# A change to a kernel

A Trainium2 kernel in Tile. Each change is traced through the code before it is run; then its result is given, and at the end why.

## The inputs

From the reference program:

~~~python
D_MODEL = 1024
BATCH = 1
SEQ = 1024
DEPTH = 1
MIX_WIDTH = D_MODEL
MLA_WIDTH = MIX_WIDTH // 2
RET_WIDTH = MIX_WIDTH - MLA_WIDTH
MLA_HEADS = 4
MLA_NOPE_DIM = 128
MLA_ROPE_DIM = 64
MLA_QK_DIM = MLA_NOPE_DIM + MLA_ROPE_DIM
MLA_V_DIM = MLA_WIDTH // MLA_HEADS
MLA_Q_RANK = 256
MLA_KV_RANK = 128
Q_BLOCK = 128
RET_HEADS = 4
RET_HEAD_DIM = RET_WIDTH // RET_HEADS
RET_CHUNK = 128
MEM_TOKENS = 256
CROSS_HEADS = 4
CROSS_HEAD_DIM = D_MODEL // CROSS_HEADS
N_GROUPS = 4
EXPERTS_PER_GROUP = 8
N_EXPERTS = N_GROUPS * EXPERTS_PER_GROUP
TOP_K = 2
EXPERT_FF = 256
ROPE_BASE = 10000.0
EPS = 1e-6
NEG_INF = -1e30
IN_SPLITS = (MLA_Q_RANK, MLA_KV_RANK, MLA_ROPE_DIM, RET_WIDTH, RET_WIDTH, RET_WIDTH, RET_WIDTH)
IN_COLS = sum(IN_SPLITS)
kernel_name = 'hybrid_mla_retention_hmoe_block'
~~~

The reference program's inputs, by name, type and shape:

~~~text
x: float32 [1, 1024, 1024]
mem: float32 [1, 256, 1024]
positions: int32 [1, 1024]
attn_norm_g: float32 [1, 1024]
w_in: float32 [1, 1024, 2496]
mla_q_norm_g: float32 [1, 256]
mla_w_uq: float32 [1, 256, 768]
mla_kv_norm_g: float32 [1, 128]
mla_w_ukv: float32 [1, 128, 1024]
mla_q_qk_g: float32 [1, 192]
mla_k_qk_g: float32 [1, 192]
ret_gn_g: float32 [1, 512]
w_out: float32 [1, 1024, 1024]
cross_norm_g: float32 [1, 1024]
mem_norm_g: float32 [1, 1024]
cross_w_q: float32 [1, 1024, 1024]
cross_w_kv: float32 [1, 1024, 2048]
cross_q_qk_g: float32 [1, 256]
cross_k_qk_g: float32 [1, 256]
cross_w_o: float32 [1, 1024, 1024]
moe_norm_g: float32 [1, 1024]
router_w_group: float32 [1, 1024, 4]
router_b_group: float32 [1, 4]
router_w_expert: float32 [1, 1024, 32]
router_b_expert: float32 [1, 32]
expert_w_gate: float32 [1, 32, 1024, 256]
expert_w_up: float32 [1, 32, 1024, 256]
expert_w_down: float32 [1, 32, 256, 1024]
~~~

## The kernel

This version passes the check below. Parts that the changes do not touch are left out, as marked.

~~~python
import math
from contextlib import ExitStack, contextmanager
import numpy as np
import concourse.bass as bass
import concourse.tile as tile
from concourse import mybir
from concourse._compat import with_exitstack
import concourse._compat as _compat
def _quiet(msg, *args, **kwargs):
    pass
_compat.warn_once_per_call_stack = _quiet
_compat.log.warn_once_per_call_stack = _quiet
try:
    bass.log.warn_once_per_call_stack = _quiet
except Exception:
    pass
F32 = mybir.dt.float32
F32R = mybir.dt.float32r
BF = mybir.dt.bfloat16
I32 = mybir.dt.int32
U32 = mybir.dt.uint32
AF = mybir.ActivationFunctionType
OP = mybir.AluOpType
AX = mybir.AxisListType
PSUM = bass.MemoryType.PSUM
DRAM = bass.MemoryType.DRAM
S = 1024
D = 1024
NT = 8
EPS = 1e-6
NE = 32
FF = 256
CAP = 96
ORDER = [8 * g + i for i in range(8) for g in range(4)]
NCHUNK = -(-S // CAP)
NH = 4
WB = 7
RB = 3
PB = 3
NGU = 5
QGU = 4
QD = 5
ND = 5
PGU = 3
PD = 2
NX = 5
WK = 2
XA = 2
RO = 1
EO = 2
OB = 4
YB = 3
HB = 3
TWO_PI = 2.0 * math.pi
C1 = 6.28125
C2 = float(np.float32(int((TWO_PI - C1) * 2 ** 22) / 2 ** 22))
C3 = float(np.float32(TWO_PI - C1 - C2))
MAGIC = 1.5 * 2 ** 23
PI_IN = 3.1415925
def shape_constants():
    lg = np.log(1.0 - 2.0 ** (-5.0 - np.arange(NH)))
    t = np.arange(S, dtype=np.float64) + 1.0
    dk = 128 ** -0.5
    up = np.exp(t[:, None] * lg[None, :])
    dn = np.exp(-t[:, None] * lg[None, :]) * dk
    c = {}
    c["ident"] = np.eye(128, dtype=np.float32)
    j = np.arange(128)
    c["tri"] = (j[:, None] <= j[None, :]).astype(np.float32)
    c["neg"] = np.where(j[None, :] <= j[:, None], 0.0, -1e30).astype(np.float32)
    c["dec"] = np.stack([dn, up], 1).astype(np.float32).reshape(NT, 128, 2 * NH).transpose(1, 0, 2).copy()
    c["tok"] = (np.arange(NT)[None, :] * 128 + j[:, None] - S).astype(np.float32)
    c["iota"] = np.broadcast_to(j[None, :], (128, 128)).astype(np.float32).copy()
    c["slot"] = (S + CAP * (np.arange(NE) // 8)[None, :] + j[:, None]).astype(np.float32)
    half = 64
    f = np.float32(10000.0) ** (-np.arange(half, dtype=np.float32) / np.float32(half))
    c["freq"] = np.broadcast_to(f.astype(np.float32), (128, half)).copy()
    return c
_CONSTS = shape_constants()
_CONST_NAMES = ["ident", "tri", "neg", "dec", "freq", "tok", "iota", "slot"]
class Layer:
    def __init__(self, tc, a, out, dbg=None, stop=None):
        self.tc, self.nc, self.a, self.out, self.dbg, self.stop = tc, tc.nc, a, out, dbg or {}, stop
        self.banks = {}
        self.ob = 1
    def slot(self, shape, dtype=F32, name="t", bufs=2, pool=None, tag=None):
        return (pool or self.P).tile(shape, dtype, name=name, tag=tag or name, bufs=bufs)
    def small(self, shape, name, dtype=F32, bufs=2):
        return self.sm.tile(shape, dtype, name=name, tag=name, bufs=bufs)
    def bank(self, role, n=512):
        pool, bufs = self.banks[role]
        t = pool.tile([128, 512], F32, name="ps_" + role, tag=role, bufs=bufs)
        return t[:, :n]
    @contextmanager
    def psum(self, **banks):
        with self.tc.tile_pool(name="ps_" + "_".join(banks), bufs=1, space=PSUM, reuse_waits="tile") as p:
            old = dict(self.banks)
            self.banks.update({k: (p, n) for k, n in banks.items()})
            yield
            self.banks = old
    def mm3(self, out, sH, sL, mH, mL, start, stop):
        mm = self.nc.tensor.matmul
        mm(out, sH, mH, start=start, stop=False)
        mm(out, sH, mL, start=False, stop=False)
        mm(out, sL, mH, start=False, stop=stop)
    def split(self, H, L, src, scale=None):
        nc = self.nc
        if scale is None:
            nc.scalar.activation(H, src, AF.Copy)
            return nc.vector.tensor_tensor(L, src, H.bitcast(F32), OP.subtract)
        else:
            nc.scalar.activation(H, src, AF.Copy, scale=scale)
            nc.vector.scalar_tensor_tensor(L, src, scale, H.bitcast(F32), OP.mult, OP.subtract)
    def transposes(self, dst, src, n):
        for i in range(n):
            self.nc.tensor.transpose(dst[:, i * 128:(i + 1) * 128], src[:, i * 128:(i + 1) * 128], self.ident)
    def rsqrt(self, out, v):
        sh = list(v.shape)
        e = self.mhalf[:, :1].to_broadcast(sh) if len(sh) == 2 else self.mhalf[:, :1, None].to_broadcast(sh)
        self.nc.gpsimd.tensor_tensor(out, v, e, OP.pow)
    def wpiece(self, srcs, n, gains, name):
        raw = self.wtile().rearrange("p (k n) -> p k n", k=2)
        pool, bufs = self.W
        H = pool.tile([128, 2, 512], F32R, name="wh", tag="wh", bufs=bufs)
        L = pool.tile([128, 2, 512], F32R, name="wl", tag="wl", bufs=bufs)
# ... lines 126 to 136 left out
    def wchunk(self, w, n, gain, nk=8):
        r = []
        for k in range(0, nk, 2):
            ks = [k, k + 1] if k + 1 < nk else [k]
            r += self.wpiece([w(i) for i in ks], n, None if gain is None else [gain[:, i:i + 1] for i in ks], "w")
        return r
    def project(self, out, xt, w, part=slice(None)):
        n = len(w)
        for k in range(n)[part]:
            self.mm3(out, xt[k][0], xt[k][1], w[k][0], w[k][1], k == 0, k == n - 1)
    def after(self, i, earlier, reason):
        self.tc.add_manual_dep(i.ins, earlier.ins.name, mybir.DependencyInfo(
            mybir.DependencyClass.NoSync, mybir.DependencyReason.SCHED_ONLY), reason=reason)
    def dump(self, name, ap):
        if name in self.dbg:
            self.nc.sync.dma_start(self.dbg[name], ap)
    def constants(self):
        nc, a, sm = self.nc, self.a, self.sm
        self.ident = sm.tile([128, 128], F32, name="ident", bufs=1)
        nc.sync.dma_start(self.ident, a["c_ident"])
        self.mhalf = sm.tile([128, 1], F32, name="mhalf", bufs=1)
        nc.gpsimd.memset(self.mhalf, -0.5)
        warm = sm.tile([128, 1], F32, name="warm", bufs=1)
        nc.gpsimd.tensor_tensor(warm, self.mhalf, self.mhalf, OP.mult)
        nc.gpsimd.tensor_tensor(warm, warm, self.mhalf, OP.pow)
        self.gain = {}
        self.load_gain("attn_norm_g", 8)
    def late_constants(self):
        nc, a, sm = self.nc, self.a, self.sm
        self.tri = self.slot([128, 128], F32, "tri", 1)
        nc.sync.dma_start(self.tri, a["c_tri"])
        negf = self.slot([128, 128], name="negf", bufs=1)
        nc.sync.dma_start(negf, a["c_neg"])
        self.negb = sm.tile([128, 128], BF, name="negb", bufs=1)
        nc.vector.tensor_copy(self.negb, negf)
        self.identb = sm.tile([128, 128], BF, name="identb", bufs=1)
        nc.vector.tensor_copy(self.identb, self.ident)
        self.dec = sm.tile([128, NT, 2, NH], F32, name="dec", bufs=1)
# ... lines 175 to 178 left out
    def load_gain(self, name, n):
        t = self.sm.tile([128, n], F32, name=name, bufs=1)
        self.nc.sync.dma_start(t, self.a[name][0].rearrange("(k p) -> p k", p=128))
        self.gain[name] = t
    def pos_tables(self):
        nc, a, sm = self.nc, self.a, self.sm
        pi = sm.tile([128, NT], I32, name="posi", bufs=1)
        nc.sync.dma_start(pi, a["positions"][0].rearrange("(t p) -> p t", p=128))
        pf = sm.tile([128, NT], F32, name="posf", bufs=1)
# ... lines 188 to 213 left out
    def mla_tables(self):
# ... lines 215 to 217 left out
        for name in ("mla_q_qk_g", "mla_k_qk_g"):
# ... lines 219 to 224 left out
            C = self.slot([128, NT, 2, 32], F32, "C" + name, 1, self.PQ)
# ... lines 226 to 231 left out
        self.ggn = sm.tile([128, 1], F32, name="ggn", bufs=1)
        nc.vector.tensor_tensor(self.ggn, gg[0], gg[1], OP.mult)
    def split_T(self, src, m, name, bufs, pool=None):
        H = self.slot([128, 512], F32R, name + "H", bufs, pool)
        L = self.slot([128, 512], F32R, name + "L", bufs, pool)
        self.split(H[:, :m * 128], L[:, :m * 128], src)
        return [(H[:, i * 128:(i + 1) * 128], L[:, i * 128:(i + 1) * 128]) for i in range(m)]
    def to_T(self, src, nblk, name, bufs, role="tr", pool=None):
        xt = []
        for b in range(0, nblk, 4):
            m = min(4, nblk - b)
            tr = self.bank(role)
            self.transposes(tr, src[:, b * 128:(b + m) * 128], m)
            xt += self.split_T(tr[:, :m * 128], m, name, bufs, pool)
        return xt
    def to_T1(self, src, m, name, bufs, vector=False, role="tr"):
        tr = self.bank(role)
        self.transposes(tr, src, m)
        t = self.slot([128, 512], F32, name, bufs)
        if vector:
            self.nc.vector.tensor_copy(t[:, :m * 128], tr[:, :m * 128])
        else:
            self.nc.scalar.activation(t[:, :m * 128], tr[:, :m * 128], AF.Copy)
        return [t[:, i * 128:(i + 1) * 128] for i in range(m)]
    def square(self, acc, src, out):
        self.nc.scalar.activation(out, src, AF.Square, accum_out=acc)
    def inv_rms(self, out, ss, n, tag):
        v = self.small(list(ss.shape), "v_" + tag)
        self.nc.vector.tensor_scalar(v, ss, 1.0 / n, EPS, OP.mult, OP.add)
        self.rsqrt(out, v)
    def wtile(self, name="raw"):
        pool, bufs = self.RW
        return pool.tile([128, 1024], F32, name=name, tag="raw", bufs=bufs)
    def phase_a(self):
        nc, a, sm = self.nc, self.a, self.sm
        x = a["x"][0]
        self.ss1 = sm.tile([128, NT], F32, name="ss1", bufs=1)
        self.ssx = sm.tile([128, NT, 2], F32, name="ssx", bufs=1)
        self.r1 = sm.tile([128, NT], F32, name="r1", bufs=1)
# ... lines 271 to 273 left out
        for tb in range(NT):
# ... lines 275 to 279 left out
            H = self.slot([128, D], F32R, "xT", 2 * NT, self.PP)
            L = self.slot([128, D], F32R, "xT", 2 * NT, self.PP)
# ... lines 282 to 295 left out
        self.css = sm.tile([128, NT, 4], F32, name="css", bufs=1)
        for tb in range(NT):
# ... lines 298 to 306 left out
    def phase_b(self):
        nc, a, sm = self.nc, self.a, self.sm
        w_in = a["w_in"][0]
        r2 = sm.tile([128, NT], F32, name="r2", bufs=1)
        nc.vector.tensor_tensor(r2, self.r1, self.r1, OP.mult)
        vs = sm.tile([128, NT, NH], F32, name="vs", bufs=1)
        nc.vector.tensor_tensor(vs, self.dec[:, :, 0, :], r2[:, :, None].to_broadcast([128, NT, NH]), OP.mult)
        os = sm.tile([128, NT, NH], F32, name="os", bufs=1)
        nc.vector.tensor_tensor(os, self.dec[:, :, 1, :], self.r1[:, :, None].to_broadcast([128, NT, NH]), OP.mult)
        rh = sm.tile([128, NT], F32, name="rh", bufs=1)
        nc.vector.tensor_scalar(rh, self.r1, 0.5, None, OP.mult)
        wc, ps = {}, {}
        def proj(i):
            h, tb = divmod(i, NT)
            if tb == 0:
                wc[h] = self.wchunk(lambda k: w_in[k * 128:(k + 1) * 128, 448:2496].rearrange(
                    "p (g c) -> p g c", g=4)[:, :, h * 128:(h + 1) * 128], 512, self.gain["attn_norm_g"])
            ps[i] = self.bank("pj")
            self.project(ps[i], self.xT[tb], wc[h])
# ... lines 326 to 396 left out
    def rope_mla(self, out, y, tb, name, heads):
        nc = self.nc
        C, Sn = self.rt[name]
        t1 = self.small([128, heads, 2, 32], "rt%d" % heads)
        nc.vector.tensor_tensor(t1, y, C[:, tb, None].to_broadcast([128, heads, 2, 32]), OP.mult)
        for s in range(2):
            nc.vector.tensor_tensor(out[:, :, s], y[:, :, 1 - s], Sn[:, tb, s, None, :].to_broadcast([128, heads, 32]),
                                    OP.mult)
        nc.vector.tensor_tensor(out, out, t1, OP.add)
    def setup_c(self):
        nc, a, sm = self.nc, self.a, self.sm
        self.cs = sm.tile([128, NT, 2], F32, name="cs", bufs=1)
        for i, n in enumerate((256, 128)):
            self.inv_rms(self.cs[:, :, i], self.css[:, :, i], n, "cs")
        self.KN, self.KR, self.V = [], [], []
        self.lat, self.keys = {}, {}
    def kv_latent(self, tb, tr=None):
# ... lines 414 to 428 left out
    def kv_products(self, tb, roles):
# ... lines 430 to 436 left out
        V = self.V[tb // 2]
# ... lines 438 to 451 left out
    def kv_keys(self, tb, more=None):
        nc = self.nc
        kn, krt, f = self.keys.pop(tb)
        KN, KR = self.KN[tb // 2], self.KR[tb // 2]
# ... lines 456 to 469 left out
    def prepare_q(self, tb):
# ... lines 471 to 480 left out
        H, L = [self.slot([128, 256], F32R, "cq" + s, 2, PP) for s in "HL"]
# ... lines 482 to 485 left out
        for i in range(2):
# ... lines 487 to 497 left out
            H, L = [self.slot([128, 3, 128], F32R, "qT" + s, 4, PP) for s in "HL"]
# ... lines 499 to 504 left out
    def phase_c(self):
        nc, a, sm = self.nc, self.a, self.sm
        KN, KR, V = self.KN, self.KR, self.V
        def scores(tb, h, qT, fq):
# ... lines 509 to 534 left out
            P = []
# ... lines 536 to 546 left out
        def values(tb, h, P, po):
            PT = []
# ... lines 549 to 559 left out
        self.sx1 = sm.tile([128, NT, 2], F32, name="sx1", bufs=1)
# ... lines 561 to 564 left out
        for tb in range(NT):
# ... lines 566 to 569 left out
            for h in range(NH):
                P = scores(tb, h, *pre[tb])
# ... lines 572 to 587 left out
    def out_weights(self, k0):
        nc, sm = self.nc, self.sm
        g = None
        if k0:
            g = sm.tile([128, 4], F32, name="go", bufs=1)
            nc.sync.dma_start(g, self.a["ret_gn_g"][0].rearrange("(k p) -> p k", p=128))
        w = self.a["w_out"][0]
        return [self.wchunk(lambda k: w[(k0 + k) * 128:(k0 + k + 1) * 128, c * 512:(c + 1) * 512], 512, g, 4)
                for c in range(2)]
# ... lines 597 to 622 left out
    def phase_d(self):
        nc, sm = self.nc, self.sm
        self.rx1 = sm.tile([128, NT], F32, name="rx1", bufs=1)
        t = self.small([128, NT], "t8")
        nc.vector.tensor_tensor(t, self.sx1[:, :, 0], self.sx1[:, :, 1], OP.add)
        self.inv_rms(self.rx1, t, D, "rx1")
    def phase_e0(self):
# ... lines 630 to 635 left out
        ggc = sm.tile([128, 2], F32, name="ggc", bufs=1)
        nc.vector.tensor_tensor(ggc, gg[0], gg[1], OP.mult)
        self.mT = []
        for m in range(2):
# ... lines 640 to 642 left out
            for i in range(2):
                self.square(sq[:, i:i + 1], mt[:, i * 512:(i + 1) * 512], self.slot([128, 512], name="ckn", pool=self.CK))
            nc.vector.tensor_tensor(sq[:, 2:3], sq[:, 0:1], sq[:, 1:2], OP.add)
            self.inv_rms(sq[:, 3:4], sq[:, 2:3], D, "rm")
# ... lines 647 to 649 left out
    def phase_e1(self):
# ... lines 651 to 654 left out
        for c in range(4):
            wc = self.wchunk(lambda k: w[k * 128:(k + 1) * 128, c * 512:(c + 1) * 512], 512, self.gain["mem_norm_g"])
            for m in range(2):
                p = self.bank("pj")
                self.project(p, mT[m], wc)
                if c >= 2:
                    v = [self.slot([128, 512], F32R, "cV" + s, 4, self.KV) for s in "HL"]
# ... lines 662 to 666 left out
                for h in range(2):
                    self.square(st[:, h:h + 1], ph[:, h], self.slot([128, 256], BF, "jm", 1, self.CK))
                f = self.small([128, 2], "fk")
                self.inv_rms(f, st, 256, "fk")
# ... lines 671 to 679 left out
    def w_q(self):
        w = self.a["cross_w_q"][0]
        self.wq = [self.wchunk(lambda k: w[k * 128:(k + 1) * 128, c * 512:(c + 1) * 512], 512,
                               self.gain["cross_norm_g"]) for c in range(2)]
    def w_o(self, c):
        w = self.a["cross_w_o"][0]
        return self.wchunk(lambda k: w[k * 128:(k + 1) * 128, c * 512:(c + 1) * 512], 512, None)
    def load_x1(self, tb):
        x1 = self.slot([128, D], F32, "x1", 2, self.X1)
        self.nc.sync.dma_start(x1, self.x1d[tb * 128:(tb + 1) * 128, :])
        return x1
    def phase_e(self):
        nc = self.nc
        steps = [(pair + j, c) for pair in range(0, NT, 2) for c in range(2) for j in range(2)]
        N = len(steps)
        x1T, p, q, P, PT = {}, {}, {}, {}, {}
        def blocks(n):
            if n < N and steps[n][1] == 0:
                tb = steps[n][0]
                if tb >= 2:
                    self.x1.append(self.load_x1(tb))
                x1T[tb] = self.to_T(self.x1[tb], 8, "x1T", 4, pool=self.XT)
        def queries(n, half):
            if n < N:
                tb, c = steps[n]
                if half == 0:
                    p[n] = self.bank("pj")
                self.project(p[n], x1T[tb], self.wq[c], slice(4 * half, 4 * half + 4))
                if half:
                    q[n] = self.cross_q(p.pop(n), self.rx1[:, tb:tb + 1])
        def transposed(n):
            if n % 2 == 0:
                PT[n // 2] = [self.slot([128, 4, 256], F32R, "PT" + s, 1) for s in "HL"]
            tr = self.bank("trb")
            self.transposes(tr, P.pop(n), 4)
            t = slice(n % 2 * 128, n % 2 * 128 + 128)
            self.split(*[x[:, :, t] for x in PT[n // 2]], tr.rearrange("p (k t) -> p k t", k=4))
        def output(tb):
            rows = slice(tb * 128, (tb + 1) * 128)
            oc = self.slot([128, D], F32, "x1", 2, self.X1)
            nc.sync.dma_start(oc.rearrange("p (k t) -> p k t", k=8), self.ocd[:, rows].rearrange("(k p) t -> p k t", p=128))
            oT = []
            for i in range(2):
                oT += self.split_T(oc[:, i * 512:(i + 1) * 512], 4, "x1T", 4, self.XT)
            xr = self.slot([128, 512], name="cq")
            nc.sync.dma_start(xr, self.x1d[rows, :512])
            p = self.bank("pj")
            self.project(p, oT, self.wo[0])
            nc.vector.tensor_tensor(xr, p, xr, OP.add)
            self.square(self.s2[:, tb, 0:1], xr, p)
            nc.sync.dma_start(self.x1d[rows, :512], xr)
        self.s2 = self.sm.tile([128, NT, 3], F32, name="s2", bufs=1)
        blocks(0)
        queries(0, 0)
        queries(0, 1)
        for n in range(N):
            tb, c = steps[n]
            if n == 8:
                self.wo = [self.w_o(0)]
            qn, f = q.pop(n)
            qT = self.to_T(qn, 4, "qT", 2)
            blocks(n + 1)
            queries(n + 1, 0)
            if n and n % 2 == 0:
                self.cross_values(steps[n - 1][1], steps[n - 1][0] - 1, PT.pop(n // 2 - 1))
            P[n] = self.cross_weights(c, qT, f)
            queries(n + 1, 1)
            if n >= N - EO:
                output(n - N + EO)
            transposed(n)
        self.cross_values(1, NT - 2, PT.pop(N // 2 - 1))
    def cross_q(self, p, r):
        nc = self.nc
        q = self.slot([128, 512], name="cq")
        nc.scalar.activation(q, p, AF.Copy, scale=r)
        st = self.small([128, 2], "stq")
        for h in range(2):
            self.square(st[:, h:h + 1], q[:, h * 256:(h + 1) * 256], p[:, h * 256:(h + 1) * 256])
        f = self.small([128, 2], "fcq")
        self.inv_rms(f, st, 256, "fcq")
        nc.vector.tensor_scalar(f, f, 1.0 / 16, None, OP.mult)
        return q, f
    def cross_weights(self, c, qT, f):
        nc = self.nc
        s = self.bank("sc")
        for h in range(2):
            K = self.cK[2 * c + h]
# ... lines 767 to 774 left out
        P = self.slot([128, 512], name="cP")
# ... lines 776 to 785 left out
    def cross_values(self, c, pair, PT):
        nc = self.nc
        for h in range(2):
            po = self.bank("po")
            for d in range(2):
                vs = slice(h * 256 + d * 128, h * 256 + d * 128 + 128)
                for m in range(2):
                    VH, VL = self.cV[m][c]
                    self.mm3(po[:, d * 256:(d + 1) * 256], VH[:, vs], VL[:, vs], PT[0][:, 2 * h + m], PT[1][:, 2 * h + m],
                             m == 0, m == 1)
            oc = self.slot([128, 512], name="oc")
            nc.scalar.activation(oc, po, AF.Copy)
            rows = slice(c * 512 + h * 256, c * 512 + h * 256 + 256)
            for dst in [self.ocd] + ([self.dbg["oc"]] if "oc" in self.dbg else []):
                nc.sync.dma_start(dst[rows, pair * 128:(pair + 2) * 128].rearrange("(k p) t -> p k t", p=128),
                                  oc.rearrange("p (k t) -> p k t", k=2))
    def phase_f(self, more):
        nc, a, sm = self.nc, self.a, self.sm
        w = self.wo + [self.w_o(1)]
        self.RW = (self.P, 2)
        s2 = self.s2
        r2 = sm.tile([128, NT], F32, name="rx2", bufs=1)
        x2s, ocs, oTs, hms, pls = {}, {}, {}, {}, {}
        swap = lambda x: x.rearrange("t (p k) -> t k p", k=8)
        def load_oc(tb):
            if tb < NT:
                rows = slice(tb * 128, (tb + 1) * 128)
                ocs[tb] = [self.slot([128, 4, 128], name="ocl", bufs=OB, pool=self.OT) for _ in range(2)]
                for i in range(2):
                    nc.sync.dma_start(ocs[tb][i], self.ocd[i * 512:(i + 1) * 512, rows].rearrange("(k p) t -> p k t", p=128))
        def load_x2(tb):
            if tb < NT:
                x2s[tb] = self.slot([128, D], F32, "x2", 3)
                nc.sync.dma_start(x2s[tb], self.x1d[tb * 128:(tb + 1) * 128, :])
        def begin(tb):
            if tb < NT:
                oTs[tb] = []
                for oc in ocs.pop(tb):
                    oTs[tb] += self.split_T(oc.rearrange("p k t -> p (k t)"), 4, "oT", 4, self.OT)
        def column(tb, c):
            if c == 0 and tb < EO:
                return
            x2 = x2s[tb]
            cols = slice(c * 512, (c + 1) * 512)
            p = self.bank("pj")
            self.project(p, oTs[tb], w[c])
            nc.vector.tensor_tensor(x2[:, cols], p, x2[:, cols], OP.add)
            self.square(s2[:, tb, c:c + 1], x2[:, cols], p)
            if tb == NT - 1:
                ps = slice(c * 64, (c + 1) * 64)
                if c == 0:
                    hms[tb] = self.wtile("hm").rearrange("t (k p) -> t k p", k=8)
                nc.vector.tensor_tensor(hms[tb][:, :, ps], swap(x2)[:, :, ps], swap(self.gb)[:, :, ps], OP.mult)
        def logits(tb, i):
            if i == 0:
                pls[tb] = self.bank("pl", 36)
            xT = self.to_T1(x2s[tb][:, i * 512:(i + 1) * 512], 4, "hT", 2)
            for k in range(4):
                nc.tensor.matmul(pls[tb], xT[k], self.wr[:, 4 * i + k], start=(i + k == 0), stop=(i + k == 4))
        def norm(tb):
            nc.vector.tensor_tensor(s2[:, tb, 2:3], s2[:, tb, 0:1], s2[:, tb, 1:2], OP.add)
            self.inv_rms(r2[:, tb:tb + 1], s2[:, tb, 2:3], D, "rx2")
        def end(tb):
            x2, pl = x2s[tb], pls[tb]
            rows = slice(tb * 128, (tb + 1) * 128)
            r = r2[:, tb:tb + 1]
            if tb == NT - 1:
                hm = hms[tb]
                nc.scalar.activation(hm, hm, AF.Copy, scale=r)
            else:
                hm = self.wtile("hm").rearrange("t (k p) -> t k p", k=8)
                for i in range(2):
                    ks = slice(4 * i, 4 * i + 4)
                    nc.vector.scalar_tensor_tensor(hm[:, ks], swap(x2)[:, ks], r, swap(self.gb)[:, ks], OP.mult, OP.mult)
            nc.sync.dma_start(self.hmd[rows, :], hm.rearrange("t k p -> t (k p)"))
            nc.sync.dma_start(self.out[rows, :], x2)
            if "x2" in self.dbg:
                nc.sync.dma_start(self.dbg["x2"][rows, :], x2)
            self.logits(tb, pl, r)
        for tb in range(2):
            load_oc(tb)
            begin(tb)
            load_x2(tb)
        load_oc(2)
        column(0, 0)
        self.route_start()
        load_x2(2)
        for tb in range(NT):
            if tb + 1 < NT:
                column(tb + 1, 0)
            if tb == NT - 2:
                more()
                for n in range(PD, QD - 1):
                    self.load_down(n)
                for n in range(PGU, QGU):
                    self.load_up(n)
            if tb == NT - 1:
                self.load_down(QD - 1)
                logits(tb, 0)
            column(tb, 1)
            norm(tb)
            begin(tb + 2)
            load_oc(tb + 3)
            if tb:
                self.choose(tb - 1)
                self.weigh(tb - 1)
            if tb % 2 == 0 and tb // 2 < PGU:
                self.load_up(tb // 2)
            elif tb % 2 and tb // 2 < PD:
                self.load_down(tb // 2)
            for i in range(1 if tb == NT - 1 else 0, 2):
                logits(tb, i)
            end(tb)
            load_x2(tb + 3)
        self.choose(NT - 1)
        self.route_end()
    def route_start(self):
        nc, a, G = self.nc, self.a, self.G
        one = lambda shape, name, dtype=F32, pool=G: pool.tile(shape, dtype, name=name, bufs=1)
        self.gb = one([128, D], "gmoe", pool=self.P)
        nc.sync.dma_start(self.gb, a["moe_norm_g"][0].partition_broadcast(128))
        self.wr = one([128, 8, 36], "wr", pool=self.P)
        gm = one([128, 8], "gm", pool=self.P)
        nc.sync.dma_start(gm, a["moe_norm_g"][0].rearrange("(k p) -> p k", p=128))
        nc.sync.dma_start(self.wr[:, :, :4], a["router_w_group"][0].rearrange("(k p) n -> p k n", p=128))
        nc.sync.dma_start(self.wr[:, :, 4:], a["router_w_expert"][0].rearrange("(k p) n -> p k n", p=128))
        nc.vector.tensor_tensor(self.wr, self.wr, gm[:, :, None].to_broadcast([128, 8, 36]), OP.mult)
        self.rbias = one([128, 36], "rbias")
        nc.sync.dma_start(self.rbias[:, :4], a["router_b_group"][0].partition_broadcast(128))
        nc.sync.dma_start(self.rbias[:, 4:], a["router_b_expert"][0].partition_broadcast(128))
        self.tok = one([128, NT], "tok")
        nc.sync.dma_start(self.tok, a["c_tok"])
        self.iota = one([128, 128], "iota")
        nc.sync.dma_start(self.iota, a["c_iota"])
        self.empty = one([128, NE], "empty")
        nc.sync.dma_start(self.empty, a["c_slot"])
        tri = one([128, 128], "trir", pool=self.P)
        nc.sync.dma_start(tri, a["c_tri"])
        self.trib = one([128, 128], "trib", BF)
        nc.vector.tensor_tensor(self.trib, tri, self.ident, OP.subtract)
        self.ones = one([128, 128], "ones", BF)
        nc.vector.memset(self.ones, 1.0)
        self.oh = one([128, NT, 2, NE], "oh")
        self.gates = one([128, NT, 2], "gates")
        self.place = one([128, NT, 2], "place")
        self.cum = one([128, NT + 1, NE], "cum", BF)
        nc.vector.memset(self.cum[:, 0], 0.0)
        self.zg = one([128, NT, 8], "zg")
        nc.vector.memset(self.zg, -3e38)
        self.base = one([128, NT], "base")
        self.lg, self.ch = {}, {}
        self.pl = self.bank("li", 2 * NE)
    def rt_tile(self, n, name, dtype=F32):
        return self.G.tile([128, n], dtype, name=name, tag="g_" + name, bufs=2)
    def logits(self, tb, pl, r):
        V, bias = self.nc.vector, self.rbias
        zb, lg = self.rt_tile(32, "zb"), self.rt_tile(36, "lg")
        V.scalar_tensor_tensor(self.zg[:, tb, :4], pl[:, :4], r, bias[:, :4], OP.mult, OP.add)
        V.scalar_tensor_tensor(zb, pl[:, 4:], r, bias[:, 4:], OP.mult, OP.add)
        V.tensor_scalar(lg, pl, r, None, OP.mult)
        self.lg[tb] = zb, lg
    def choose(self, tb):
        nc, t = self.nc, self.rt_tile
        V, zg, zb = nc.vector, self.zg[:, tb], self.lg[tb][0]
        mg, ig = t(8, "mg"), t(8, "ig", U32)
        V.max(mg, zg)
        V.max_index(ig, mg, zg)
        gf, ohg = t(1, "gf"), t(4, "ohg")
        V.tensor_copy(gf, ig[:, :1])
        V.tensor_scalar(ohg, self.iota[:, :4], gf, None, OP.is_equal)
        w32, z8 = t(32, "w32"), t(8, "z8")
        sel = lambda x: (x.rearrange("p (g e) -> p e g", g=4), ohg[:, None, :].to_broadcast([128, 8, 4]))
        V.tensor_tensor(w32.rearrange("p (e g) -> p e g", g=4), *sel(zb), OP.mult)
        V.tensor_reduce(z8, w32.rearrange("p (e g) -> p e g", g=4), axis=AX.X, op=OP.add)
        me, ie = t(8, "me"), t(8, "ie", U32)
        V.max(me, z8)
        V.max_index(ie, me, z8)
        ef, fe, g8 = t(2, "ef"), t(2, "fe"), t(1, "g8")
        V.tensor_scalar(g8, gf, 8.0, None, OP.mult)
        V.tensor_copy(ef, ie[:, :2])
        V.tensor_scalar(fe, ef, g8, None, OP.add)
        V.tensor_scalar(self.base[:, tb:tb + 1], gf, -float(CAP), self.tok[:, tb:tb + 1], OP.mult, OP.add)
        oh = self.oh[:, tb]
        for i in range(2):
            V.tensor_scalar(oh[:, i], self.iota[:, :NE], fe[:, i:i + 1], None, OP.is_equal)
        ind = t(NE, "ind", BF)
        V.tensor_tensor(ind, oh[:, 0], oh[:, 1], OP.add)
        pr = self.bank("pr", NE)
        nc.tensor.matmul(pr, self.ones, self.cum[:, tb], start=True, stop=False)
        nc.tensor.matmul(pr, self.trib, ind, start=False, stop=True)
        wr = t(2 * NE, "wr2").rearrange("p (i e) -> p i e", i=2)
        V.tensor_tensor(wr, pr[:, None, :].to_broadcast([128, 2, NE]), oh, OP.mult)
        V.tensor_reduce(self.place[:, tb], wr, axis=AX.X, op=OP.add)
        V.tensor_tensor(self.cum[:, tb + 1], self.cum[:, tb], ind, OP.add)
        self.ch[tb] = ohg, ef
        self.list_part(self.pl, tb, 0, tb == 0, tb == NT - 1)
    def weigh(self, tb):
        nc, t = self.nc, self.rt_tile
        V = nc.vector
        lg, (ohg, ef) = self.lg[tb][1], self.ch[tb]
        gl, el = lg[:, :4], lg[:, 4:]
        sel = lambda x: (x.rearrange("p (g e) -> p e g", g=4), ohg[:, None, :].to_broadcast([128, 8, 4]))
        nm, es = t(2, "nm"), t(8, "es")
        V.tensor_reduce(nm[:, 0:1], gl, axis=AX.X, op=OP.max)
        w = t(32, "w32")
        V.tensor_tensor(w.rearrange("p (e g) -> p e g", g=4), *sel(el), OP.mult)
        V.tensor_reduce(es, w.rearrange("p (e g) -> p e g", g=4), axis=AX.X, op=OP.add)
        V.tensor_reduce(nm[:, 1:2], es, axis=AX.X, op=OP.max)
        V.tensor_scalar(nm, nm, -1.0, None, OP.mult)
        su = t(2, "su")
        nc.scalar.activation(gl, gl, AF.Exp, bias=nm[:, 0:1], accum_out=su[:, 0:1])
        nc.scalar.activation(es, es, AF.Exp, bias=nm[:, 1:2], accum_out=su[:, 1:2])
        V.reciprocal(su, su)
        V.tensor_scalar(gl, gl, su[:, 0:1], None, OP.mult)
        V.tensor_scalar(es, es, su[:, 1:2], None, OP.mult)
        V.tensor_tensor(gl, gl, ohg, OP.mult)
        gw = t(2, "gw")
        V.tensor_reduce(gw[:, 0:1], gl, axis=AX.X, op=OP.add)
        w8 = t(16, "w8").rearrange("p (i e) -> p i e", i=2)
        for i in range(2):
            V.tensor_scalar(w8[:, i], self.iota[:, :8], ef[:, i:i + 1], None, OP.is_equal)
        V.tensor_tensor(w8, w8, es[:, None, :].to_broadcast([128, 2, 8]), OP.mult)
        tp = t(2, "tp")
        V.tensor_reduce(tp, w8, axis=AX.X, op=OP.add)
        V.tensor_tensor(gw[:, 1:2], tp[:, 0:1], tp[:, 1:2], OP.add)
        V.reciprocal(gw[:, 1:2], gw[:, 1:2])
        V.tensor_scalar(self.gates[:, tb], tp, gw[:, 0:1], gw[:, 1:2], OP.mult, OP.mult)
        self.list_part(self.pl, tb, 1, tb == 0, tb == NT - 1)
    def list_part(self, pl, tb, s, first, last):
        nc, G = self.nc, self.G
        if s == 0:
            v = G.tile([128, 2], F32, name="v", tag="v", bufs=2)
            nc.vector.tensor_scalar(v, self.place[:, tb], -1.0, self.base[:, tb:tb + 1], OP.mult, OP.add)
            self.A = [G.tile([128, CAP], F32, name="A", tag="A", bufs=4) for _ in range(2)]
        else:
            v = self.gates[:, tb]
        for i in range(2):
            if s == 0:
                nc.vector.tensor_scalar(self.A[i], self.iota[:, :CAP], self.place[:, tb, i:i + 1], None, OP.is_equal)
            B = G.tile([128, NE], F32, name="B", tag="B", bufs=4)
            nc.vector.tensor_scalar(B, self.oh[:, tb, i], v[:, i:i + 1], None, OP.mult)
            nc.tensor.matmul(pl[:CAP, s * NE:(s + 1) * NE], self.A[i], B, start=first and i == 0 and s == 0,
                             stop=last and i == 1, skip_group_check=True)
    def list_rows(self, pl):
        V = self.nc.vector
        idx, src = [self.G.tile([128, NE], I32, name=n, tag=n, bufs=2) for n in ("idx", "src")]
        row = self.G.tile([128, NE], F32, name="row", tag="row", bufs=1)
        V.tensor_tensor(row[:CAP], pl[:CAP, :NE], self.empty[:CAP], OP.add)
        V.tensor_scalar(src[:CAP], row[:CAP], float(S - 1), None, OP.min)
        self.listed = V.tensor_copy(idx[:CAP], row[:CAP])
        return src, idx
    def list_gates(self, pl):
        gate = self.G.tile([128, NE], F32, name="gate", tag="gate", bufs=2)
        self.nc.vector.tensor_copy(gate[:CAP], pl[:CAP, NE:2 * NE])
        return gate
    def route_end(self):
        nc, G = self.nc, self.G
        self.src, self.idx = self.list_rows(self.pl)
        self.weigh(NT - 1)
        self.gate = self.list_gates(self.pl)
        pc = self.bank("pr", NE)
        nc.tensor.matmul(pc, self.ones, self.cum[:, NT], start=True, stop=True)
        self.cnt = G.tile([128, 1], F32, name="cnt", bufs=1)
        nc.vector.tensor_reduce(self.cnt, pc, axis=AX.X, op=OP.max)
    def chunks(self):
        nc = self.nc
        c = self.M.tile([128, FF], F32, name="c", tag="act", bufs=2)[:, 0:1]
        n = self.G.tile([128, 1], I32, name="nch", bufs=1)
        nc.vector.tensor_scalar(c, self.cnt, float(CAP - 1), 1.0 / CAP, OP.add, OP.mult)
        nc.vector.tensor_scalar(n, c, -0.5 + 0.5 / CAP, None, OP.add)
        return nc.values_load(n[0:1, 0:1], min_val=1, max_val=NCHUNK)
    def expert_weight(self, t, i, e):
        w = self.a[("expert_w_gate", "expert_w_up", "expert_w_down")[i]][0]
        w = w[e] if isinstance(e, int) else w[bass.ds(e, 1)].rearrange("o r n -> (o r) n")
        k = 8 if i < 2 else 2
        t = t.rearrange("p (k n) -> p k n", k=k)
        self.nc.sync.dma_start(t, w.rearrange("(p k) n -> p k n" if i < 2 else "(k p) n -> p k n", k=k))
        return t
    def load_up(self, n, part=slice(0, 2), late=None):
        for i in range(2)[part]:
            t = self.ring("gu", 2 * n + i, 2 * NGU, 2 * PGU, 2 * QGU)
            if late:
                self.after(self.nc.gpsimd.tensor_copy(t[0:1, 0:1], self.ident[0:1, 0:1]), late, "gather first")
            self.wgu.setdefault(n, []).append(self.expert_weight(t, i, ORDER[n]))
    def load_down(self, n):
        self.wd.append(self.expert_weight(self.ring("dn", n, ND, PD, QD), 2, ORDER[n]))
    def ring(self, name, r, n, pre, more):
        r %= n
        return (self.R if r < pre else self.R2 if r < more else self.MW).tile([128, 2 * D], F32, name="raw", tag="%s%d" % (name, r), bufs=1)
    def expert_gather(self, xg, rows, bounds=None):
        return self.nc.gpsimd.indirect_dma_start(out=xg[:CAP], out_offset=None, in_=self.hmd,
                                          in_offset=bass.IndirectOffsetOnAxis(ap=rows, axis=0),
                                          bounds_check=bounds, oob_is_err=bounds is None)
    def expert_x(self, xg):
        nc = self.nc
        xT = []
        for b in range(2):
            tr = self.bank("tr")
            for k in range(4):
                c = (4 * b + k) * 128
                nc.tensor.transpose(tr[:, k * CAP:(k + 1) * CAP], xg[:CAP, c:c + 128], self.ident[:CAP, :CAP])
            H, L = [self.M.tile([128, 4 * CAP], F32R, name="x" + s, tag="x" + s, bufs=3) for s in "HL"]
            self.split(H, L, tr[:, :4 * CAP])
            xT += [(H[:, k * CAP:(k + 1) * CAP], L[:, k * CAP:(k + 1) * CAP]) for k in range(4)]
        return xT
    def expert_up(self, p, xT, raw, half, first=False):
        for j in (2 * half, 2 * half + 1):
            H, L = [self.MW.tile([128, 2, 2, FF], F32R, name=s, tag=s, bufs=HB) for s in "HL"]
            for i in range(2):
                l = self.split(H[:, :, i], L[:, :, i], raw[i][:, 2 * j:2 * j + 2])
                if first:
                    self.after(l, self.listed, "rows of the lists first")
            for k in range(2):
                n = 2 * j + k
                self.mm3(p, *xT[n], H[:, k].rearrange("p s n -> p (s n)"), L[:, k].rearrange("p s n -> p (s n)"),
                         n == 0, n == 7)
    def expert_act(self, p):
        nc, M = self.nc, self.M
        sl = M.tile([128, FF], F32, name="sl", tag="sl", bufs=2)
        nc.scalar.activation(sl[:CAP], p[:, :FF], AF.Silu)
        act = M.tile([128, FF], F32, name="act", tag="act", bufs=2)
        nc.vector.tensor_tensor(act[:CAP], sl[:CAP], p[:, FF:], OP.mult)
        return act
    def expert_actT(self, act):
        tr = self.bank("tra")
        for j in range(2):
            self.nc.tensor.transpose(tr[:, j * CAP:(j + 1) * CAP], act[:CAP, j * 128:(j + 1) * 128],
                                     self.ident[:CAP, :CAP])
        aT = self.M.tile([128, 2 * CAP], F32, name="aT", tag="aT", bufs=2)
        self.nc.scalar.activation(aT, tr[:, :2 * CAP], AF.Copy)
        return aT
    def expert_out(self, act, wd, gate, rows):
        nc = self.nc
        act = self.expert_actT(act)
        y = self.M.tile([128, D], F32, name="y", tag="y", bufs=YB)
        for c in range(2):
            cs = slice(c * 512, (c + 1) * 512)
            py = self.bank("py")
            for j in range(2):
                nc.tensor.matmul(py[:CAP], act[:, j * CAP:(j + 1) * CAP], wd[:, j, cs], start=(j == 0), stop=(j == 1))
            if c:
                nc.vector.tensor_scalar(y[:CAP, cs], py[:CAP], gate, None, OP.mult)
            else:
                nc.scalar.activation(y[:CAP, cs], py[:CAP], AF.Copy, scale=gate)
        return nc.gpsimd.indirect_dma_start(out=self.out, out_offset=bass.IndirectOffsetOnAxis(ap=rows, axis=0), in_=y[:CAP],
                                     in_offset=None, compute_op=OP.add, bounds_check=S - 1,
                                     oob_is_err=False)
    def moe(self):
        tc, nc, M = self.tc, self.nc, self.M
        sums = []
        xb = self.xb = [M.tile([128, D], F32, name="xg%d" % i, bufs=1) for i in range(NX)]
# ... lines 1137 to 1149 left out
        for e in range(NE):
# ... lines 1151 to 1157 left out
            if e >= 4:
                earlier = sums[e - 4:e - 3] if e < NE - 1 else sums[e - 4:e]
                for i in earlier:
                    tc.add_manual_dep(sums[e], i.name, mybir.DependencyInfo(mybir.DependencyClass.Sync,
# ... lines 1162 to 1172 left out
    def overflow(self):
        tc, nc, M = self.tc, self.nc, self.M
        with tc.For_i(1, self.n):
# ... lines 1176 to 1184 left out
            with tc.For_i(0, NE) as e:
                ic = M.tile([128, 2], I32, name="ic", bufs=1)
                for i in range(2):
                    nc.sync.dma_start(ic[:CAP, i:i + 1], self.ixd[:CAP, i * NE:(i + 1) * NE][:, bass.ds(e, 1)])
                gc = M.tile([128, 1], F32, name="gc", bufs=1)
# ... lines 1190 to 1198 left out
    def run(self):
        tc = self.tc
        with ExitStack() as es:
            E = es.enter_context
            self.sm = E(tc.tile_pool(name="sm", bufs=1))
            dr = E(tc.tile_pool(name="dr", bufs=1, space=DRAM))
            self.x1d = dr.tile([S, D], F32, name="x1d")
            self.hmd = dr.tile([S, D], F32, name="hmd")
            self.cd = dr.tile([S, 448], F32, name="cd")
            self.mrd = dr.tile([S, 512], F32, name="mrd")
            self.mad = dr.tile([512, S], F32, name="mad")
            self.ocd = dr.tile([D, S], F32, name="ocd")
            self.ixd = dr.tile([128, 2 * NE], I32, name="ixd")
            self.gtd = dr.tile([128, NE], F32, name="gtd")
            pool = lambda name, side=None: tc.tile_pool(name=name, bufs=1, reuse_waits="tile", side=side)
# ... lines 1214 to 1252 left out
                def more():
                    first.close()
                    self.R2 = es.enter_context(pool("R2"))
# ... lines 1256 to 1265 left out
def kernel_body(ctx, tc, a, out):
    Layer(tc, a, out).run()
_INS = ['x', 'mem', 'positions', 'attn_norm_g', 'w_in', 'mla_q_norm_g', 'mla_w_uq', 'mla_kv_norm_g', 'mla_w_ukv',
# ... lines 1269 to 1271 left out
def kernel(**inputs):
# ... lines 1273 to 1276 left out
    for name in _INS + ["c_" + n for n in _CONST_NAMES]:
# ... lines 1278 to 1281 left out
        aps[name] = nc.dram_tensor(f"in_{name}_dram", a.shape, mybir.dt.from_np(a.dtype), kind="ExternalInput").ap()
    out = nc.dram_tensor("out_0_dram", (S, D), F32, kind="ExternalOutput").ap()
# ... lines 1284 to 1288 left out
~~~

## The check

Each version is built for the chip and then run in the instruction-level simulator with its race detector on. The run must end, and the outputs must be finite and agree with the reference within bounds. A version can fail by a data race, a semaphore race, a deadlock, NaN or inf, wrong values, a read of memory that it has not written, or a refusal by the build. The simulator fills memory that was never written with NaN and refuses most reads of bytes that still belong to an earlier tile. Tile gives a tile its slot at its first write; tiles of one tag take their slots in the order in which the code first writes them, while other ready work may be reordered; a deadlock over slots is found when the kernel is built. The race detector takes semaphore waits and drains, with what follows from them, as order. Queue order serves between TensorE's matmuls and transposes, except in the row-tile case below; on another engine it does not order a compute instruction's write after an earlier compute instruction's read, whatever the distance. It also counts as data races, when nothing orders them, two engines on one PSUM bank and 32-partition quadrant, reads included; two matmuls from different row tiles of one tiling mode into one bank and quadrant; and two Pool instructions in which different Q7 cores both read or both write the same 16 partitions, the cores being counted from each operand's start partition. A wait on an engine's compute instruction covers its earlier compute instructions. Most reads of SBUF or PSUM bytes last written under another tensor's name are refused, padding included.

## Change 1, to the kernel above

~~~diff
--- before.py
+++ after.py
@@ -47,8 +47,10 @@
 WK = 2
 XA = 2
 RO = 1
-EO = 2
+EO = 6
+F_ORDER = [0, 6, 7, 1, 2, 3, 4, 5]
 OB = 4
+LO = [0, 1, 2, 4, 5, 7, 9, 9, 9]
 YB = 3
 HB = 3
 TWO_PI = 2.0 * math.pi
@@ -71,13 +73,12 @@
     c["dec"] = np.stack([dn, up], 1).astype(np.float32).reshape(NT, 128, 2 * NH).transpose(1, 0, 2).copy()
     c["tok"] = (np.arange(NT)[None, :] * 128 + j[:, None] - S).astype(np.float32)
     c["iota"] = np.broadcast_to(j[None, :], (128, 128)).astype(np.float32).copy()
-    c["slot"] = (S + CAP * (np.arange(NE) // 8)[None, :] + j[:, None]).astype(np.float32)
     half = 64
     f = np.float32(10000.0) ** (-np.arange(half, dtype=np.float32) / np.float32(half))
     c["freq"] = np.broadcast_to(f.astype(np.float32), (128, half)).copy()
     return c
 _CONSTS = shape_constants()
-_CONST_NAMES = ["ident", "tri", "neg", "dec", "freq", "tok", "iota", "slot"]
+_CONST_NAMES = ["ident", "tri", "neg", "dec", "freq", "tok", "iota"]
 class Layer:
     def __init__(self, tc, a, out, dbg=None, stop=None):
         self.tc, self.nc, self.a, self.out, self.dbg, self.stop = tc, tc.nc, a, out, dbg or {}, stop
@@ -720,7 +721,7 @@
             nc.sync.dma_start(oc.rearrange("p (k t) -> p k t", k=8), self.ocd[:, rows].rearrange("(k p) t -> p k t", p=128))
             oT = []
             for i in range(2):
-                oT += self.split_T(oc[:, i * 512:(i + 1) * 512], 4, "x1T", 4, self.XT)
+                oT += self.split_T(oc[:, i * 512:(i + 1) * 512], 4, "oTe", 2, self.XT)
             xr = self.slot([128, 512], name="cq")
             nc.sync.dma_start(xr, self.x1d[rows, :512])
             p = self.bank("pj")
@@ -734,7 +735,7 @@
         queries(0, 1)
         for n in range(N):
             tb, c = steps[n]
-            if n == 8:
+            if n == 5:
                 self.wo = [self.w_o(0)]
             qn, f = q.pop(n)
             qT = self.to_T(qn, 4, "qT", 2)
@@ -823,15 +824,14 @@
                 for oc in ocs.pop(tb):
                     oTs[tb] += self.split_T(oc.rearrange("p k t -> p (k t)"), 4, "oT", 4, self.OT)
         def column(tb, c):
-            if c == 0 and tb < EO:
-                return
             x2 = x2s[tb]
             cols = slice(c * 512, (c + 1) * 512)
-            p = self.bank("pj")
-            self.project(p, oTs[tb], w[c])
-            nc.vector.tensor_tensor(x2[:, cols], p, x2[:, cols], OP.add)
-            self.square(s2[:, tb, c:c + 1], x2[:, cols], p)
-            if tb == NT - 1:
+            if c or tb >= EO:
+                p = self.bank("pj")
+                self.project(p, oTs[tb], w[c])
+                nc.vector.tensor_tensor(x2[:, cols], p, x2[:, cols], OP.add)
+                self.square(s2[:, tb, c:c + 1], x2[:, cols], p)
+            if tb == F_ORDER[-1]:
                 ps = slice(c * 64, (c + 1) * 64)
                 if c == 0:
                     hms[tb] = self.wtile("hm").rearrange("t (k p) -> t k p", k=8)
@@ -849,7 +849,7 @@
             x2, pl = x2s[tb], pls[tb]
             rows = slice(tb * 128, (tb + 1) * 128)
             r = r2[:, tb:tb + 1]
-            if tb == NT - 1:
+            if tb == F_ORDER[-1]:
                 hm = hms[tb]
                 nc.scalar.activation(hm, hm, AF.Copy, scale=r)
             else:
@@ -862,42 +862,39 @@
             if "x2" in self.dbg:
                 nc.sync.dma_start(self.dbg["x2"][rows, :], x2)
             self.logits(tb, pl, r)
-        for tb in range(2):
-            load_oc(tb)
-            begin(tb)
-            load_x2(tb)
-        load_oc(2)
-        column(0, 0)
+        at = lambda i: F_ORDER[i] if i < NT else NT
+        for i in range(2):
+            load_oc(at(i))
+            begin(at(i))
+            load_x2(at(i))
+        load_oc(at(2))
+        column(at(0), 0)
         self.route_start()
-        load_x2(2)
-        for tb in range(NT):
-            if tb + 1 < NT:
-                column(tb + 1, 0)
-            if tb == NT - 2:
+        load_x2(at(2))
+        loads = [(self.load_up, 0), (self.load_down, 0), (self.load_up, 1), (self.load_down, 1), (self.load_up, 2),
+                 (self.load_down, 2), (self.load_up, 3), (self.load_down, 3), (self.load_down, 4)]
+        for i in range(NT):
+            tb = at(i)
+            if i + 1 < NT:
+                column(at(i + 1), 0)
+            if i == 1:
                 more()
-                for n in range(PD, QD - 1):
-                    self.load_down(n)
-                for n in range(PGU, QGU):
-                    self.load_up(n)
-            if tb == NT - 1:
-                self.load_down(QD - 1)
+            if i == NT - 1:
                 logits(tb, 0)
             column(tb, 1)
             norm(tb)
-            begin(tb + 2)
-            load_oc(tb + 3)
-            if tb:
-                self.choose(tb - 1)
-                self.weigh(tb - 1)
-            if tb % 2 == 0 and tb // 2 < PGU:
-                self.load_up(tb // 2)
-            elif tb % 2 and tb // 2 < PD:
-                self.load_down(tb // 2)
-            for i in range(1 if tb == NT - 1 else 0, 2):
-                logits(tb, i)
+            begin(at(i + 2))
+            load_oc(at(i + 3))
+            if i:
+                self.choose(i - 1, at(i - 1))
+                self.weigh(i - 1, at(i - 1))
+            for f, n in loads[LO[i]:LO[i + 1]]:
+                f(n)
+            for k in range(1 if i == NT - 1 else 0, 2):
+                logits(tb, k)
             end(tb)
-            load_x2(tb + 3)
-        self.choose(NT - 1)
+            load_x2(at(i + 3))
+        self.choose(NT - 1, at(NT - 1))
         self.route_end()
     def route_start(self):
         nc, a, G = self.nc, self.a, self.G
@@ -917,8 +914,6 @@
         nc.sync.dma_start(self.tok, a["c_tok"])
         self.iota = one([128, 128], "iota")
         nc.sync.dma_start(self.iota, a["c_iota"])
-        self.empty = one([128, NE], "empty")
-        nc.sync.dma_start(self.empty, a["c_slot"])
         tri = one([128, 128], "trir", pool=self.P)
         nc.sync.dma_start(tri, a["c_tri"])
         self.trib = one([128, 128], "trib", BF)
@@ -932,7 +927,6 @@
         nc.vector.memset(self.cum[:, 0], 0.0)
         self.zg = one([128, NT, 8], "zg")
         nc.vector.memset(self.zg, -3e38)
-        self.base = one([128, NT], "base")
         self.lg, self.ch = {}, {}
         self.pl = self.bank("li", 2 * NE)
     def rt_tile(self, n, name, dtype=F32):
@@ -944,7 +938,7 @@
         V.scalar_tensor_tensor(zb, pl[:, 4:], r, bias[:, 4:], OP.mult, OP.add)
         V.tensor_scalar(lg, pl, r, None, OP.mult)
         self.lg[tb] = zb, lg
-    def choose(self, tb):
+    def choose(self, at, tb):
         nc, t = self.nc, self.rt_tile
         V, zg, zb = nc.vector, self.zg[:, tb], self.lg[tb][0]
         mg, ig = t(8, "mg"), t(8, "ig", U32)
@@ -964,22 +958,21 @@
         V.tensor_scalar(g8, gf, 8.0, None, OP.mult)
         V.tensor_copy(ef, ie[:, :2])
         V.tensor_scalar(fe, ef, g8, None, OP.add)
-        V.tensor_scalar(self.base[:, tb:tb + 1], gf, -float(CAP), self.tok[:, tb:tb + 1], OP.mult, OP.add)
         oh = self.oh[:, tb]
         for i in range(2):
             V.tensor_scalar(oh[:, i], self.iota[:, :NE], fe[:, i:i + 1], None, OP.is_equal)
         ind = t(NE, "ind", BF)
         V.tensor_tensor(ind, oh[:, 0], oh[:, 1], OP.add)
         pr = self.bank("pr", NE)
-        nc.tensor.matmul(pr, self.ones, self.cum[:, tb], start=True, stop=False)
+        nc.tensor.matmul(pr, self.ones, self.cum[:, at], start=True, stop=False)
         nc.tensor.matmul(pr, self.trib, ind, start=False, stop=True)
         wr = t(2 * NE, "wr2").rearrange("p (i e) -> p i e", i=2)
         V.tensor_tensor(wr, pr[:, None, :].to_broadcast([128, 2, NE]), oh, OP.mult)
         V.tensor_reduce(self.place[:, tb], wr, axis=AX.X, op=OP.add)
-        V.tensor_tensor(self.cum[:, tb + 1], self.cum[:, tb], ind, OP.add)
+        V.tensor_tensor(self.cum[:, at + 1], self.cum[:, at], ind, OP.add)
         self.ch[tb] = ohg, ef
-        self.list_part(self.pl, tb, 0, tb == 0, tb == NT - 1)
-    def weigh(self, tb):
+        self.list_part(self.pl, tb, 0, at == 0, at == NT - 1)
+    def weigh(self, at, tb):
         nc, t = self.nc, self.rt_tile
         V = nc.vector
         lg, (ohg, ef) = self.lg[tb][1], self.ch[tb]
@@ -1010,29 +1003,24 @@
         V.tensor_tensor(gw[:, 1:2], tp[:, 0:1], tp[:, 1:2], OP.add)
         V.reciprocal(gw[:, 1:2], gw[:, 1:2])
         V.tensor_scalar(self.gates[:, tb], tp, gw[:, 0:1], gw[:, 1:2], OP.mult, OP.mult)
-        self.list_part(self.pl, tb, 1, tb == 0, tb == NT - 1)
+        self.list_part(self.pl, tb, 1, at == 0, at == NT - 1)
     def list_part(self, pl, tb, s, first, last):
         nc, G = self.nc, self.G
         if s == 0:
-            v = G.tile([128, 2], F32, name="v", tag="v", bufs=2)
-            nc.vector.tensor_scalar(v, self.place[:, tb], -1.0, self.base[:, tb:tb + 1], OP.mult, OP.add)
             self.A = [G.tile([128, CAP], F32, name="A", tag="A", bufs=4) for _ in range(2)]
-        else:
-            v = self.gates[:, tb]
         for i in range(2):
             if s == 0:
                 nc.vector.tensor_scalar(self.A[i], self.iota[:, :CAP], self.place[:, tb, i:i + 1], None, OP.is_equal)
             B = G.tile([128, NE], F32, name="B", tag="B", bufs=4)
-            nc.vector.tensor_scalar(B, self.oh[:, tb, i], v[:, i:i + 1], None, OP.mult)
+            v = self.gates[:, tb, i:i + 1] if s else self.tok[:, tb:tb + 1]
+            nc.vector.tensor_scalar(B, self.oh[:, tb, i], v, None, OP.mult)
             nc.tensor.matmul(pl[:CAP, s * NE:(s + 1) * NE], self.A[i], B, start=first and i == 0 and s == 0,
                              stop=last and i == 1, skip_group_check=True)
     def list_rows(self, pl):
         V = self.nc.vector
         idx, src = [self.G.tile([128, NE], I32, name=n, tag=n, bufs=2) for n in ("idx", "src")]
-        row = self.G.tile([128, NE], F32, name="row", tag="row", bufs=1)
-        V.tensor_tensor(row[:CAP], pl[:CAP, :NE], self.empty[:CAP], OP.add)
-        V.tensor_scalar(src[:CAP], row[:CAP], float(S - 1), None, OP.min)
-        self.listed = V.tensor_copy(idx[:CAP], row[:CAP])
+        V.tensor_scalar(src[:CAP], pl[:CAP, :NE], float(S), float(S - 1), OP.add, OP.min)
+        self.listed = V.tensor_scalar(idx[:CAP], pl[:CAP, :NE], float(S), None, OP.add)
         return src, idx
     def list_gates(self, pl):
         gate = self.G.tile([128, NE], F32, name="gate", tag="gate", bufs=2)
@@ -1041,7 +1029,7 @@
     def route_end(self):
         nc, G = self.nc, self.G
         self.src, self.idx = self.list_rows(self.pl)
-        self.weigh(NT - 1)
+        self.weigh(NT - 1, F_ORDER[-1])
         self.gate = self.list_gates(self.pl)
         pc = self.bank("pr", NE)
         nc.tensor.matmul(pc, self.ones, self.cum[:, NT], start=True, stop=True)
~~~

### Trace

1. The hunks, in order.
- `EO` 2 to 6; new `F_ORDER`, `LO`.
- Constant `slot` is dropped from the table and from `_CONST_NAMES`.
- `output` splits into new tags `oTeH`/`oTeL`, 2 slots each, pool `XT`.
- `self.wo` is loaded at `n == 5` instead of 8 (tags `wh`, `wl`, `raw`).
- `column` skips only the projection for `c == 0, tb < EO`; the early `hm` goes to block `F_ORDER[-1]` = 5, in `end` too.
- The loop of `phase_f` follows `F_ORDER`; `more()` moves to `i == 1`; expert loads follow `LO`.
- `empty`, `base`, `v`, `row` are removed; `choose` and `weigh` index `cum` and the `pl` flags by `at`.
- `list_part` uses `tok`; `list_rows` reads `pl` directly and adds `S`.

2. Is `ocd` complete when `output` reads it? `steps` is (0,0),(1,0),(0,1),(1,1),(2,0),... and N = 16. `cross_values(steps[n-1][1], steps[n-1][0]-1, ...)` writes pair 0 at n = 2, 4, pair 2 at n = 6, 8, and pair 4 at n = 10 (c=0) and n = 12 (c=1). `output(n - N + EO)` is `output(n-10)`: block 0 at n = 10, block 2 at n = 12, block 4 at n = 14, block 5 at n = 15. Every read follows both halves of its pair, and Tile tracks the DRAM tile, so no column is read early.

3. Tag `x1` (2 slots) now serves both `load_x1` and `oc`. Order of first writes: x1(5) at n = 8, oc0 at n = 10, x1(6) in `blocks(12)` at n = 11, oc1 at n = 11, x1(7) in `blocks(13)` at n = 12, then oc2 to oc5. Each x1 tile is read only by the transposes in `blocks`, and each oc only by its split, both written before the next allocation. x1(7) needs x1(6) or oc1 released, and x1(6) was transposed at n = 11. No slot waits on later code. The `x1d` rows that `output` overwrites (0 to 5) were loaded by n = 8.

4. Tags `oTeH`/`oTeL`: `output` takes 2 tiles of each, all read by its own `project`. The next `output` waits only on those matmuls. Had `x1T` been kept, its 4 slots would be held by a pair of blocks until their c=1 queries; the new tag removes that cycle. The growth is 2 tags × 2 slots × 2 KiB = 8 KiB per partition. The pools are opened in the unprinted part of `run`, so the total cannot be formed.

5. Tag `cq` (2 slots) holds `q[n+1]` and `xr`. At n = 10, `q[10]` was consumed by `to_T` at the top, `queries(11,1)` writes `q[11]`, and `xr` takes the slot of `q[10]`. At n = 11, `q[12]` takes the slot of `q[11]` (transposed at the top), and `xr` takes that of the earlier `xr` (stored). Bank `pj`: `p.pop(n)` has ended the query bank's use before `output` asks. The pattern closes on every trip to n = 15.

6. Can `w_o(0)` get slots at n = 5? `wchunk` with `nk=8` makes 4 pieces, each one tile of `wh` and one of `wl`. `wq` holds 8 of each until the last query of c=0 (n = 13) and of c=1 (n = 15). `wo[0]` needs 4 more. In the passing code it is first read at n = 14, after `queries(13, ·)` has released `wq[0]`, so 8 slots could have sufficed there. Now `output(0)` reads it at n = 10, ahead of `queries(12)` and `queries(13)`, which needs 12 slots. `WB = 7` is below the 8 that `wq` holds at once, so `WB` cannot be the count in this phase. The setting of `self.W` is in the unprinted part of `run`. The passing code already requests these tiles at n = 8, with `wq[0]` in use to n = 13. With fewer than 12 slots, `output(0)` would also hold a `cq` slot that later queries need, and the build would find a deadlock. The printed lines do not show the count.

7. `phase_f` slots. `x2` (3): blocks 0, 6, 7 load first, and `load_x2(at(3))` follows `end(0)`. `oT` (4 per tag): blocks 0 and 6 fill it, and `begin(7)` follows `column(0,1)`. `ocl` (4): `load_oc(7)` follows `begin(0)`. The positions match the old loop with names permuted. `ocd` columns for 6 and 7 come from the last two `cross_values` calls, written before `phase_f`.

8. Sums. `s2[:, tb, 0]` comes from `output` for 0 to 5 and from `column` for 6 (i = 0) and 7 (i = 1). `x2` for 0 to 5 loads the updated left half of `x1d`. `logits(5, 0)` at i = 7 reads columns 0:512, already final. `hms[5]` is written at i = 6 with `ps = 0:64`, which under `swap` is columns 0:512; `gb` comes from `route_start`. Tag `raw` has 2 slots: hm(3) at i = 5, hms[5] at i = 6, then hm(4) takes hm(3)'s slot after its store. All bytes have a writer first.

9. `more()` at i = 1 runs `first.close()`. In the old code it followed `column(7, 0)`, the last reader of `w[0]`. Now the last projection with c = 0 is `column(at(2), 0)` = `column(7, 0)` at i = 1, just above `more()`. Blocks 1 to 5 skip it, so `w[0]` is dead at the close in both versions. The contents of `first` are not printed.

10. Loads. `LO` gives up0 at i=0, down0 at 1, up1 and down1 at 2 and 3 (slices 2:4 at i=2, 4:5 at i=3). Corrected: i=2 loads up1 and down1, i=3 up2, i=4 down2 and up3, i=5 down3 and down4. `R2` is first needed for down2 (`r >= PD`) and up3 (`r = 6 >= 2*PGU`), both at i = 4, after `more()`. The set and the order of `wd` equal the old ones.

11. Routing. `cum[:, at]` runs 0 to 8 in visiting order, so places stay unique per expert and `cum[:, NT]` is still the total. `start` fires once, at `at == 0, s == 0, i == 0`. The Trainium skill's page "PSUM — Partial Sum Buffer" states that this clears the bits of the whole bank, so the gate columns are overwritten on first write and then accumulate. `zb`/`lg` (2 slots) are consumed one trip later.

12. Lists. A filled entry is `(token - S) + S` = token, as before. An empty entry is now 1024 rather than a distinct value above it; `src` clamps to 1023, and the scatter drops 1024 by `bounds_check=S - 1, oob_is_err=False`. The Trainium skill's page "DMA: Bandwidth & Descriptors" warns that repeated destination indices lose writes; the rows in bounds are still unique. Each `tensor_scalar` has one PSUM input and an int32 SBUF output, and both are on VectorE. `self.listed` is still set. Whether the unprinted body of `overflow` names `base` or `empty` is not shown; its list calls go through `list_part` and `list_rows` only if those lines say so, which cannot be confirmed.

13. No printed line yields a fault. Open points include, in unprinted lines, the slot count of `wh`/`wl` (step 6) and the 8 KiB in `XT`, and, besides, the handling of repeated out-of-bounds indices. The riskiest new access is `project(p, oT, self.wo[0])` at n = 10, fed by the load under `if n == 5`, and the early `first.close()` is closed by `if c or tb >= EO`. The forecast is a pass, with a slot deadlock and a space refusal as the next likeliest results.

Verdict before the run: it passes the check (chance of passing: 60 in 100).

### Result

The version passed the check.

## Why change 1 passed

A near version deadlocked:

~~~text
DeadlockException: Deadlock detected!
Tile raw_8541 (needed by I-8544, InstDMACopy from kernel.py::129) is waiting for a slot of tag 'raw' (without tag= or offset=, a tile's tag is its name) of pool 'RW' (bufs=2); all of that tag's slots are held by raw_8527, raw_8534.
Tile x1TH_8077 (needed by I-8079, InstActivation from kernel.py::108) is waiting for a slot of tag 'x1TH' (without tag= or offset=, a tile's tag is its name) of pool 'XT' (bufs=4); all of that tag's slots are held by x1TH_7874, x1TH_7883, x1TH_7970, x1TH_7979.
[cut]
~~~

From that version to this one (the hunks that bear on the fault; 8 others are left out):

~~~diff
--- before.py
+++ after.py
@@ -48,6 +48,8 @@
 XA = 2
 RO = 1
-EO = 4
+EO = 6
+F_ORDER = [0, 6, 7, 1, 2, 3, 4, 5]
 OB = 4
+LO = [0, 1, 2, 4, 5, 7, 9, 9, 9]
 YB = 3
 HB = 3
@@ -720,5 +722,5 @@
             oT = []
             for i in range(2):
-                oT += self.split_T(oc[:, i * 512:(i + 1) * 512], 4, "x1T", 4, self.XT)
+                oT += self.split_T(oc[:, i * 512:(i + 1) * 512], 4, "oTe", 2, self.XT)
             xr = self.slot([128, 512], name="cq")
             nc.sync.dma_start(xr, self.x1d[rows, :512])
~~~

The tightest place is the slot use of `output`, whose first call moves to n = 10 with `EO = 6`. The line that keeps it right is `oT += self.split_T(oc[:, i * 512:(i + 1) * 512], 4, "oTe", 2, self.XT)`.

The rule comes from the code and the message: a tile waits for a slot of its own tag, and the build fails when the holders are released only by later work that is itself held up behind that tile. Each `blocks` call at a step with c=0 takes 2 tiles of `x1TH`, so a pair of blocks fills all 4 slots until its c=1 queries.

The near version has `EO = 4` and keeps tag `"x1T"`. Its `output(0)` runs at n = 12, just after `blocks(13)`. Blocks 6 and 7 then hold the 4 slots until `queries(14, ·)` and `queries(15, ·)`, which are written at n = 13 and 14. The message shows this: `x1TH_8077` waits while `x1TH_7874`, `x1TH_7883`, `x1TH_7970` and `x1TH_7979` hold the slots, likely blocks 6 and 7. The `raw_8541` wait is likely downstream. No program was built, so nothing reached a chip.

The original shared `x1T` safely. With `EO = 2`, `output(0)` came at n = 14, after block 6's last reader `queries(14, 1)` at n = 13.

The `oTe` tiles are released by the `project` of their own `output`.

The trace in hindsight. Step 4 decided it: it named the cycle on the 4 `x1T` slots that the near version's message shows, and the `oTe` tag that removes it. Step 10's first list (down1 placed at i = 3 instead of i = 2) was corrected within the step; the corrected schedule matches `LO`. Step 6 gives n = 13 and n = 15 for the last queries of c=0 and c=1; these are step indices, and the queries are written on trips n = 12 and n = 14. Step 3 says that tag `x1` now serves both `load_x1` and `oc`, but the original already shared it. Step 12 calls the old empty entries values above 1024, but the first one of group 0 was 1024 itself. None of these slips bears on the result.

The simulator pass settles the open doubts for this check: the `wh`/`wl` slots suffice for `wq` and `wo[0]` together (step 6), the 8 KiB fits in `XT` (step 4), and the repeated index 1024 is accepted (step 12). It settles nothing about that scatter on the chip. Steps 4, 6, 9 and 12 leaned on left-out lines of `run` and `overflow` and said so.

To carry over. When a stage that shares a pool tag with a pipelined loop is moved to an earlier trip, count the tag's live tiles at that trip and find where their last readers are written. If all slots are held by tiles whose readers come later, the build can deadlock, as it did here.
